# A change to a kernel

A Trainium2 kernel in raw Bass. Each change is traced through the code before it is run; then its result is given, and at the end why.

## The inputs

From the reference program:

~~~python
D_MODEL = 2048
BATCH = 1
SEQ = 256
DEPTH = 2
CHUNK = 64
N_MIXERS = 2
N_A = (DEPTH + N_MIXERS - 1) // N_MIXERS
N_B = DEPTH // N_MIXERS
A_HEADS = 16
A_HEAD_DIM = D_MODEL // A_HEADS
A_LEFT_CHUNKS = 8
A_PAD = A_LEFT_CHUNKS * CHUNK
A_BAND = (A_LEFT_CHUNKS + 1) * CHUNK
A_REL_CLIP = 128
B_HEADS = 8
B_QK_DIM = D_MODEL // (2 * B_HEADS)
B_V_DIM = 2 * B_QK_DIM
Q_BLOCK = 128
T5_BUCKETS = 32
T5_MAX_DIST = 128
D_FF = 4 * D_MODEL
EPS = 1e-6
NEG_INF = -1e30
kernel_name = "hybrid_chunkband_diffattn_sqrelu_trunk"
_drawn_inputs = setup_inputs
def setup_inputs(seed: int = 0) -> dict:
    key = jax.random.key(seed)
    ks = jax.random.split(key, 12)
    f32 = jnp.float32
    x = jax.random.normal(ks[0], (BATCH, SEQ, D_MODEL), f32)
    norm_g = 1.0 + 0.05 * jax.random.normal(ks[1], (DEPTH, 4, D_MODEL), f32)
    a_w_qkv = jax.random.normal(ks[2], (N_A, D_MODEL, 3 * D_MODEL), f32) * D_MODEL ** -0.5
    a_w_o = jax.random.normal(ks[3], (N_A, D_MODEL, D_MODEL), f32) * D_MODEL ** -0.5
    a_rel_bias = 0.5 * jax.random.normal(ks[4], (N_A, 2 * A_REL_CLIP + 1, A_HEADS), f32)
    b_w_qkv = jax.random.normal(ks[5], (N_B, D_MODEL, 3 * D_MODEL), f32) * D_MODEL ** -0.5
    b_w_o = jax.random.normal(ks[6], (N_B, D_MODEL, D_MODEL), f32) * D_MODEL ** -0.5
    b_lambda = 0.1 * jax.random.normal(ks[7], (N_B, 4, B_QK_DIM), f32)
    b_subln_g = 1.0 + 0.05 * jax.random.normal(ks[8], (N_B, B_V_DIM), f32)
    t5_bias = 0.5 * jax.random.normal(ks[9], (T5_BUCKETS, B_HEADS), f32)
    w_up = jax.random.normal(ks[10], (DEPTH, D_MODEL, D_FF), f32) * D_MODEL ** -0.5
    w_down = jax.random.normal(ks[11], (DEPTH, D_FF, D_MODEL), f32) * D_FF ** -0.5
    return {"x": x, "norm_g": norm_g, "a_w_qkv": a_w_qkv, "a_w_o": a_w_o,
            "a_rel_bias": a_rel_bias, "b_w_qkv": b_w_qkv, "b_w_o": b_w_o,
            "b_lambda": b_lambda, "b_subln_g": b_subln_g, "t5_bias": t5_bias,
            "w_up": w_up, "w_down": w_down}
def setup_inputs(seed=0):
    import zlib
    import numpy as np
    out = dict(_drawn_inputs(seed))
    spreads = {}
    factors = {}
    for name, (base, spread) in spreads.items():
        noise = np.random.default_rng([zlib.crc32(name.encode()), seed]).standard_normal(out[name].shape)
        drawn = base * np.exp(spread * noise) if base else spread * noise
        out[name] = jnp.asarray(drawn.astype(out[name].dtype))
    for name, factor in factors.items():
        out[name] = (out[name] * factor).astype(out[name].dtype)
    return out
~~~

## The kernel

This version passes the check below. Parts that the changes do not touch are left out, as marked.

~~~python
from contextlib import ExitStack
import math
import numpy as np
import concourse.bass as bass
from concourse import mybir
F32 = mybir.dt.float32
F32R = mybir.dt.float32r
ALU = mybir.AluOpType
ACT = mybir.ActivationFunctionType
AX_X = mybir.AxisListType.X
MULT, ADD, SUB, MAX = ALU.mult, ALU.add, ALU.subtract, ALU.max
P = 128
# ... lines 13 to 16 left out
NB = 512
SUBS = 8
SLOTS = 4
# ... lines 20 to 36 left out
def trunk_kernel(nc, x, norm_g, a_w_qkv, a_w_o, a_rel_bias, b_w_qkv, b_w_o, b_lambda,
                 b_subln_g, t5_bias, w_up, w_down, out):
    _, SEQ, D = x.shape
    DEPTH = norm_g.shape[0]
    F = w_up.shape[2]
    C = D // P
    T = SEQ // P
    A_HEADS = a_rel_bias.shape[2]
# ... lines 45 to 47 left out
    VB = b_subln_g.shape[1]
    GROUPS = F // D
# ... lines 50 to 52 left out
    assert (D, SEQ, T, C, DEPTH) == (2048, 256, 2, 16, 2) and A_HEADS == 16 and B_HEADS == 8 and VB == 256
    LOGW = SEQ + P
    QH = NB // P
    QUADS = D // NB
    BQ = QH // 2
    O = 3 * QUADS
    MLP = O + 4
# ... lines 60 to 67 stand in the diff
    ctx = ExitStack()
    with ctx:
        def sb(name, shape, dt=F32):
            return ctx.enter_context(nc.sbuf_tensor(name, shape, dt))
        def sem(name):
            return ctx.enter_context(nc.semaphore(name))
        raw = sb("raw", [P, SLOTS, 4, NB])
# ... lines 75 to 82 stand in the diff
              nc.sbuf_tensor("kT", [P, QH, SEQ], F32) as kT,
# ... lines 84 to 94 stand in the diff
        bias = sb("bias", [P, A_HEADS, SEQ])
# ... lines 96 to 102 stand in the diff
        lam = sb("lam", [P, 4, P])
        lamj = sb("lamj", [P, 2, P])
        lamd = sb("lamd", [P, 2])
        lame = sb("lame", [P, 2])
        neglam = sb("neglam", [P, 1])
        half_neg = sb("half_neg", [P, 2])
        ssy = sb("ssy", [P, T, 4])
        ssh = sb("ssh", [P, T, BLOCKS])
        ss = sb("ss", [P, T])
        var = sb("var", [P, T])
        rstd = sb("rstd", [P, T])
        rpre = sb("rpre", [P, T])
        rq = sb("rq", [P, T])
        rB = sb("rB", [P, SEQ])
        mx = sb("mx", [P, 2, 2])
# ... lines 118 to 124 stand in the diff
        hi_done = sem("hi_done")
        lo_done = sem("lo_done")
        sub_used = sem("sub_used")
        bank_free = [sem("bank0_free"), sem("bank1_free")]
        x_landed = [sem(f"x{n}_landed") for n in range(BLOCKS)]
        g_landed = [sem("g0_landed"), sem("g_landed")]
        gain_landed = sem("gain_landed")
        gain_used = sem("gain_used")
        y_squared = sem("y_squared")
# ... lines 134 to 140 left out
        half_done = sem("half_done")
        h_squared = sem("h_squared")
        var_done = sem("var_done")
        rstd_done = sem("rstd_done")
        h_done = sem("h_done")
# ... lines 146 to 157 stand in the diff
        maxed = sem("maxed")
        max_done = sem("max_done")
        probs_done = sem("probs_done")
        inverted = sem("inverted")
        weighed = sem("weighed")
# ... lines 163 to 171 left out
        o_split = sem("o_split")
# ... lines 173 to 179 left out
        o_w = [rows(a_w_o[0]), rows(b_w_o[0])]
# ... lines 181 to 186 left out
        def plans(l):
            loop = dict(LOOP[l], L_BANK=(PS[6], PS[6] if l == 0 else PS[7]), T_BANK=PS[7] if l == 0 else PS[6],
                        O=PS[7], X_BANK=PS[6])
            end = dict(TAIL[l], L_BANK=(PS[6], PS[7]), T_BANK=PS[4], O=PS[5], X_BANK=PS[4])
            return loop, end
        def heads0(l, a):
            return QH * a if l == 0 else A_HEADS + BQ * a
# ... lines 194 to 197 left out
        def _(sp):
            def load(w, u, chunk, col):
                for n in range(SLOTS):
                    sp.wait_ge(lo_done, 8 * u + 2 * n + 2)
                    sp.dma_start(raw[:, n, :, :], w[:, bass.ds(chunk + 4 * n, 4), bass.ds(col, NB)]
                                 ).then_inc(landed[n], 16)
            for l in range(DEPTH):
                u0 = l * PER_LAYER
# ... lines 206 to 213 stand in the diff
                    with sp.Fori(0, 4) as i:
                        load(down_w[l], u0 + MLP + 4 + 8 * g + i, g * C, i * NB)
            for n in range(BLOCKS):
                sp.wait_ge(h_done, 2 * BLOCKS * (2 * DEPTH - 1) + 2 * n + 2)
                sp.dma_start(out[0, :, n * NB:(n + 1) * NB].rearrange("(t p) d -> p t d", p=P),
                             h[:, :, n * NB:(n + 1) * NB]).then_inc(out_done, 16)
            sp.wait_ge(out_done, 16 * BLOCKS)
        @block.gpsimd
        def _(pool):
            def load_gain(n):
                if n:
                    pool.wait_ge(gain_used, 8 * n)
# ... lines 226 to 231 left out
            def spread_bias(n, heads):
                pool.dma_start(e_dram[n][0:heads, :, :],
                               erow[0:heads, :].unsqueeze(1).to_broadcast([heads, P, REL + 1])).then_inc(e_stored, 16)
# ... lines 235 to 286 left out
        def _(act):
            def split_hi(u, s):
                if s % 2 == 0:
                    act.wait_ge(landed[s // 2], 16 * u + 16)
                act.wait_ge(sub_used, 8 * u + s + 1)
                act.activation(w_hi[:, s % SLOTS, :, :], raw[:, s // 2, 2 * (s % 2):2 * (s % 2) + 2, :],
                               ACT.Copy).then_inc(hi_done, 1)
            def split_ahead(u, p):
                split_hi(u + (p + AHEAD) // SUBS, (p + AHEAD) % SUBS)
            def unit_done(u):
                act.wait_ge(sub_used, 8 * u + 8 + SLOTS)
            def xT_split(n, q):
                if q == 0 and n < 2:
                    act.wait_ge(g_landed[n], 16 if n == 0 else 16 * (2 * DEPTH - 1))
                act.wait_ge(tp_done, 8 * n + q + 1)
                for c in (2 * q, 2 * q + 1):
                    ins = act.activation(xT_hi[:, c, :], TURN[q % 4][:, (c % 2) * SEQ:(c % 2 + 1) * SEQ],
                                         ACT.Copy, scale=gcol[:, n, c:c + 1])
                ins.then_inc(xT_hi_done, 1)
            def h_squares(n, k):
                for t in range(T):
                    if n:
                        act.wait_ge(h_done, 2 * BLOCKS * (n - 1) + 2 * k + t + 1)
                    act.activation(y[:, t, k * NB:(k + 1) * NB], h[:, t, k * NB:(k + 1) * NB], ACT.Square,
                                   accum_out=ssh[:, t, k:k + 1]).then_inc(h_squared, 1)
            def enter(n):
                for q in range(3):
                    xT_split(n, q)
# ... lines 315 to 322 stand in the diff
                act.dma_start(h[:, :, n * NB:(n + 1) * NB], x[0, :, n * NB:(n + 1) * NB].rearrange(
                    "(t p) d -> p t d", p=P)).then_inc(x_landed[n], 16)
            split_hi(0, 0)
            for q in range(3):
                xT_split(0, q)
                if q < 2:
                    split_hi(0, q + 1)
            for l in range(DEPTH):
                u0 = l * PER_LAYER
                def attend_maps(plan, p, j0):
                    maps = 1 if l == 0 else 2
                    for hd in at(plan, "L", p):
                        for m in range(maps):
                            slot = maps * hd + m
                            act.wait_ge(max_done, j0 + slot + 1)
                            for t in range(T):
                                ins = act.activation(p_sb[:, slot, half_cols(t)], s_sb[:, slot % 2, half_cols(t)],
                                                     ACT.Exp, bias=nm[:, slot % 2, t:t + 1],
                                                     accum_out=rs[:, slot, t:t + 1])
                            ins.then_inc(probs_done, 1)
                def attend_heads(plan, p, n0, c0):
                    for hd in at(plan, "V", p):
                        n = n0 + hd
                        act.wait_ge(o_done, n + 1)
                        if l == 0:
                            act.activation(oh_hi[:, one(c0 + hd), :], plan["O"][:, 0:SEQ].unsqueeze(1), ACT.Copy
                                           ).then_inc(o_hi_done, 1)
                        else:
                            for t in range(T):
                                ins = act.activation(ojunk[:, t, :], plan["O"][:, t * VB:(t + 1) * VB], ACT.Square,
                                                     accum_out=ss[:, t:t + 1])
                            ins.then_inc(oss_done, 1)
                    for hd in at(plan, "X", p):
                        act.wait_ge(oT_done, n0 + hd + 1 - A_HEADS)
                        for e in range(VB // P):
                            ins = act.activation(oh_hi[:, one(c0 + 2 * hd + e), :],
                                                 plan["X_BANK"][:, e * SEQ:(e + 1) * SEQ].unsqueeze(1), ACT.Copy,
                                                 scale=gsubs[:, e:e + 1])
                        ins.then_inc(o_hi_done, 1)
                    for hd in at(plan, "T", p):
                        act.wait_ge(pT_done, n0 + hd + 1)
                        act.activation(pT_sb[:, hd % 2, :], plan["T_BANK"][:, 0:LOGW], ACT.Copy
                                       ).then_inc(pT_copied, 1)
                def quad(a, attending):
                    u = u0 + 3 * a
                    for p in range(3 * SUBS):
# ... lines 369 to 374 left out
                        if p == Q_OUT:
                            unit_done(u)
                            if attending:
                                act.wait_ge(logits_done, A_HEADS * l + QH * a)
                            act.activation(qT[:, 0:2, :], PS[0][:, :].rearrange("p (a b) -> p a b", a=2), ACT.Copy
                                           ).then_inc(bank_free[0], 1)
# ... lines 381 to 383 left out
                    act.activation(v[:, 0, :], PS[4][:, :], ACT.Copy, scale=rpre[:, 0:1]).then_inc(bank_free[0], 1)
                loop, end = plans(l)
                norms0 = 4 * l
                if l:
                    act.wait_ge(lam_done, 1)
                    act.activation(lame[:, :], lamd[:, :], ACT.Exp).then_inc(lame_done, 1)
# ... lines 390 to 422 stand in the diff
                            up_unit(g, i, k)
                def downs(g):
                    with act.Fori(0, 4) as i:
                        for p in range(SUBS):
                            split_ahead(u0 + MLP + 8 * g + 4 + i, p)
# ... lines 428 to 433 left out
                ups(GROUPS - 1)
                for n in range(4):
                    u = u0 + PER_LAYER - 4 + n
                    for p in range(SUBS):
                        if l < DEPTH - 1 or n < 3 or p + AHEAD < SUBS:
                            split_ahead(u, p)
                    for t in range(T):
# ... lines 441 to 447 stand in the diff
        @block.vector
        def _(dve):
            steps = [0]
            def step(ins):
                ins.then_inc(order, 1)
# ... lines 453 to 456 left out
            def split_lo(u, s):
                dve.wait_ge(hi_done, 8 * u + s + 1)
                dve.tensor_tensor(w_lo[:, s % SLOTS, :, :], raw[:, s // 2, 2 * (s % 2):2 * (s % 2) + 2, :],
                                  w_hi[:, s % SLOTS, :, :].bitcast(F32), SUB).then_inc(lo_done, 1)
            def split_ahead(u, p):
                split_lo(u + (p + AHEAD) // SUBS, (p + AHEAD) % SUBS)
            def unit_done(u):
                dve.wait_ge(sub_used, 8 * u + 8 + SLOTS)
            def power(width, n):
                dve.tensor_scalar(var[:, :], ss[:, :], 1.0 / width, EPS, MULT, ADD).then_inc(var_done, 1)
# ... lines 467 to 469 left out
            def xT_split(n, q):
                if q == 0 and n < 2:
                    dve.wait_ge(g_landed[n], 16 if n == 0 else 16 * (2 * DEPTH - 1))
                dve.wait_ge(xT_hi_done, 8 * n + q + 1)
                for c in (2 * q, 2 * q + 1):
                    ins = dve.scalar_tensor_tensor(
                        xT_lo[:, c, :], TURN[q % 4][:, (c % 2) * SEQ:(c % 2 + 1) * SEQ], gcol[:, n, c:c + 1],
                        xT_hi[:, c, :].bitcast(F32), MULT, SUB)
                ins.then_inc(xT_done, 1)
            def entering(n, p, last_block):
                if p == 0 and n:
# ... lines 481 to 494 stand in the diff
                    cols = slice(k * NB, (k + 1) * NB)
# ... lines 496 to 508 stand in the diff
                else:
                    xT_split(n + 1, 0)
                    update(n, 2, last_block)
                    xT_split(n + 1, 1)
                    xT_split(n + 1, 2)
# ... lines 514 to 520 stand in the diff
            for q in range(3):
                split_lo(0, q)
                xT_split(0, q)
            for l in range(DEPTH):
                u0 = l * PER_LAYER
                maps = 1 if l == 0 else 2
                heads = A_HEADS if l == 0 else B_HEADS
                loop, end = plans(l)
                if l:
                    dve.wait_ge(misc_landed, 32)
                    for n in range(2):
                        ins = dve.tensor_tensor_reduce(out=lamj[:, n, :], in0=lam[:, 2 * n, :], in1=lam[:, 2 * n + 1, :],
                                                       scale=1.0, scalar=0.0, op0=MULT, op1=ADD,
                                                       accum_out=lamd[:, n:n + 1])
                    ins.then_inc(lam_done, 1)
                    step(dve.tensor_scalar(gsubs[:, :], gsub[:, :], 1.0 - LAMBDA_INIT, None, MULT))
                def soft_max(j, hd, slot, logits):
# ... lines 538 to 542 left out
                    for n, t in enumerate((1, 0)):
                        dve.wait_ge(biased, 2 * j + n + 1)
                        ins = dve.reduce_max(mx[:, slot % 2, t:t + 1], s_sb[:, slot % 2, half_cols(t)], AX_X)
                    ins.then_inc(maxed, 1)
                    dve.wait_ge(maxed, j + 1)
                    dve.tensor_scalar(nm[:, slot % 2, :], mx[:, slot % 2, :], -1.0, None, MULT).then_inc(max_done, 1)
# ... lines 549 to 565 left out
                            ins = dve.tensor_scalar(on_sb[:, t, :], plan["O"][:, t * VB:(t + 1) * VB],
                                                    rstd[:, t:t + 1], None, MULT)
# ... lines 568 to 571 left out
                            dve.tensor_tensor(oh_lo[:, one(c0 + hd), :], plan["O"][:, 0:SEQ].unsqueeze(1),
                                              oh_hi[:, one(c0 + hd), :].bitcast(F32), SUB).then_inc(o_split, 1)
# ... lines 574 to 600 left out
                def quad(a, attending):
                    u = u0 + 3 * a
                    for p in range(3 * SUBS):
# ... lines 604 to 611 left out
                        if p == Q_OUT:
                            unit_done(u)
                            if attending:
                                dve.wait_ge(logits_done, A_HEADS * l + QH * a)
                            dve.tensor_copy(qT[:, 2:4, :], PS[1][:, :].rearrange("p (a b) -> p a b", a=2)
                                            ).then_inc(bank_free[1], 1)
                        if p == K_OUT:
                            unit_done(u + 1)
                            dve.wait_ge(bank_free[0], u + 1 + 3)
                            for b in range(2):
                                dve.tensor_tensor(kT[:, 2 * b:2 * b + 2, :],
                                                  PS[2 + b][:, :].rearrange("p (a b) -> p a b", a=2),
                                                  rB[:, :].unsqueeze(1).to_broadcast([P, 2, SEQ]), MULT
                                                  ).then_inc(bank_free[b], 1)
                    unit_done(u + 2)
                    dve.tensor_scalar(v[:, 1, :], PS[5][:, :], rpre[:, 1:2], None, MULT).then_inc(bank_free[1], 1)
                quad(0, False)
                dve.wait_ge(rq_done, 2 * l + 1)
                dve.wait_ge(bias_landed, 16 * (A_HEADS if l == 0 else A_HEADS + B_HEADS))
                mask = step(dve.memset(bias[0:CHUNK, 0:heads, SEQ - CHUNK:SEQ], NEG_INF))
                after(mask)
                if l:
                    dve.wait_ge(lame_done, 1)
                    after(step(dve.tensor_tensor(neglam[:, :], lame[:, 1:2], lame[:, 0:1], SUB)))
# ... lines 636 to 663 stand in the diff
                            entering(2 * l + 1, p, y_end)
# ... lines 665 to 689 stand in the diff
                            up_unit(g, i, k)
                def gained(n, dest):
                    for t in range(T):
                        dve.tensor_tensor(dest(t), y[:, t, n * NB:(n + 1) * NB], gain[:, n * NB:(n + 1) * NB], MULT
# ... lines 694 to 716 stand in the diff
                    u = u0 + PER_LAYER - 4 + n
                    for p in range(SUBS):
                        if l < DEPTH - 1 or n < 3 or p + AHEAD < SUBS:
                            split_ahead(u, p)
# ... lines 721 to 731 stand in the diff
                pe.wait_ge(lo_done, 8 * u + s + 1 + SUBS)
            def turned(u, s, pair, ready, need):
                take(u, s)
                pe.wait_ge(ready, need)
                for c in (2 * s, 2 * s + 1):
                    for m in range(4):
                        acc = PS[2 * pair + m // 2][:, (m % 2) * SEQ:(m % 2 + 1) * SEQ]
                        hi = w_hi[:, s % SLOTS, c % 2, m * P:(m + 1) * P]
                        lo = w_lo[:, s % SLOTS, c % 2, m * P:(m + 1) * P]
                        pe.matmul(acc, hi, xT_hi[:, c, :], start=(c == 0 and m % 2 == 0), stop=False,
                                  skip_group_check=True)
                        pe.matmul(acc, hi, xT_lo[:, c, :], start=False, stop=False, skip_group_check=True)
# ... lines 744 to 759 stand in the diff
                for b in range(2):
                    pe.wait_ge(bank_free[b], n + 3)
            def turn_h(n, q):
                if n:
                    pe.wait_ge(h_done, 2 * BLOCKS * (n - 1) + 2 * (q // 2) + 2)
                elif q % 2 == 0:
                    pe.wait_ge(x_landed[q // 2], 16)
                if q >= 4:
                    pe.wait_ge(xT_done, 8 * n + q - 3)
                for c in (2 * q, 2 * q + 1):
                    for t in range(T):
                        at_col = (c % 2) * SEQ + t * P
                        ins = pe.transpose(TURN[q % 4][:, at_col:at_col + P], h[:, t, c * P:(c + 1) * P], ident[:, :])
                ins.then_inc(tp_done, 1)
# ... lines 774 to 784 stand in the diff
            pe.wait_ge(ident_done, 2)
            for l in range(DEPTH):
                u0 = l * PER_LAYER
                maps = 1 if l == 0 else 2
                loop, end = plans(l)
                def attend(plan, p, j0, n0, u_free):
                    drain = plan is end
                    for hd in at(plan, "X", p):
                        pe.wait_ge(on_done, n0 + hd + 1 - A_HEADS)
                        if drain:
                            pe.wait_ge(pT_copied, n0 + 2)
                            if hd:
                                pe.wait_ge(o_split, A_HEADS + 2 * (n0 + hd - A_HEADS) + 1)
                        for e in range(VB // P):
                            for t in range(T):
                                ins = pe.transpose(plan["X_BANK"][:, e * SEQ + t * P:e * SEQ + (t + 1) * P],
                                                   on_sb[:, t, e * P:(e + 1) * P], ident[:, :])
                        ins.then_inc(oT_done, 1)
                    for hd in at(plan, "V", p):
# ... lines 804 to 806 left out
                        pT, acc = pT_sb[:, hd % 2, :], plan["O"]
                        if l == 0:
                            if drain and hd:
                                pe.wait_ge(o_split, n0 + hd + 1)
# ... lines 811 to 822 left out
                    for hd in at(plan, "T", p):
# ... lines 824 to 833 left out
                        ins.then_inc(pT_done, 1)
                    for hd in at(plan, "L", p):
                        if hd == 0:
                            banks_read(u_free - 1)
                        if hd == 0 if l == 0 else not drain or hd == 0:
                            pe.wait_ge(o_split, 1 + (n0 + hd if l == 0 else A_HEADS + 2 * (n0 + hd - A_HEADS)))
                        for m in range(maps):
                            slot = maps * hd + m
                            acc = plan["L_BANK"][slot % 2]
                            if drain and slot >= 2:
                                pe.wait_ge(max_done, j0 + slot - 1)
# ... lines 845 to 847 left out
                def quad(a, attending):
                    u = u0 + 3 * a
                    for p in range(3 * SUBS):
# ... lines 851 to 853 left out
                        if attending:
                            attend(loop, p, A_HEADS * l + QH * (a - 1), heads0(l, a - 1), u)
                        if s == 0:
                            banks_read(u + n - 2 if attending else u + n - 1 if n < 2 else u)
                        if n < 2:
                            turned(u + n, s, n, xT_done, 16 * l + s + 1)
                        else:
                            straight(u + n, s, n, xT_done, 16 * l + s + 1, xT_hi, xT_lo)
# ... lines 862 to 891 stand in the diff
                with pe.Fori(1, GROUPS) as g:
                    with pe.Fori(0, 2) as i:
                        for k in range(2):
                            up_unit(u0 + MLP + 8 * g + 2 * i + k, k)
                    downs(g)
# ... lines 897 to 914 left out
~~~

## The check

Each version is built for the chip and then run in the instruction-level simulator with its race detector on. The run must end, and the outputs must be finite and agree with the reference within bounds. A version can fail by a data race, a semaphore race, a deadlock, NaN or inf, wrong values, a read of memory that it has not written, or a refusal by the build. The simulator fills memory that was never written with NaN and refuses most reads of bytes that still belong to an earlier tile.

## Change 1, to the kernel above

~~~diff
--- before.py
+++ after.py
@@ -60,8 +60,11 @@
     PER_LAYER = MLP + 8 * GROUPS
     LOOP = [dict(L=[0, 4, 8, 12], N=[1, 5, 9, 13], T=[3, 7, 11, 15], V=[5, 9, 13, 17]),
             dict(L=[0, 10], N=[2, 12], T=[4, 14], V=[6, 16], W=[7, 17], X=[9, 19])]
-    TAIL = [dict(L=[0, 1, 3, 4], N=[1, 2, 4, 5], T=[2, 3, 5, 6], V=[3, 4, 6, 7]),
-            dict(L=[0, 2], N=[1, 3], T=[2, 4], V=[3, 5], W=[4, 6], X=[5, 7])]
+    TAIL = [dict(L=[0, 3, 5, 7], N=[1, 4, 6, 8], T=[2, 5, 7, 9], V=[4, 7, 9, 11]),
+            dict(L=[0, 4], N=[2, 6], T=[3, 7], V=[5, 9], W=[6, 10], X=[8, 12])]
+    O_ORDER = ([(0, s) for s in range(6)] + [(1, s) for s in range(6)] + [(0, 6), (0, 7), (1, 6), (1, 7)]
+               + [(n, s) for n in (2, 3) for s in range(SUBS)])
+    O_ENDS = [O_ORDER.index((n, SUBS - 1)) + 1 for n in range(4)]
     Q_OUT, K_OUT = 14, 16
     AHEAD = 3
     BLOCKS = D // NB
@@ -75,8 +78,8 @@
         w_hi = sb("w_hi", [P, SLOTS, 2, NB], F32R)
         w_lo = sb("w_lo", [P, SLOTS, 2, NB], F32R)
         h = sb("h", [P, T, D])
-        xT_hi = sb("xT_hi", [P, C, SEQ], F32R)
-        xT_lo = sb("xT_lo", [P, C, SEQ], F32R)
+        xT = sb("xT", [P, C, 2, SEQ], F32R)
+        xT_hi, xT_lo = xT[:, :, 0, :], xT[:, :, 1, :]
         oh_hi = sb("oh_hi", [P, C, SEQ], F32R)
         oh_lo = sb("oh_lo", [P, C, SEQ], F32R)
         with (nc.sbuf_tensor("qT", [P, QH, SEQ], F32) as qT,
@@ -84,11 +87,15 @@
               nc.sbuf_tensor("v", [P, T, NB], F32) as v,
               nc.sbuf_tensor("s_sb", [P, 2, LOGW], F32) as s_sb,
               nc.sbuf_tensor("p_sb", [P, QH, LOGW], F32) as p_sb,
-              nc.sbuf_tensor("ojunk", [P, T, VB], F32) as ojunk):
+              nc.sbuf_tensor("ojunk", [P, T, VB], F32) as ojunk,
+              nc.sbuf_tensor("on_sb", [P, T, VB], F32) as on_sb):
             pass
         y = sb("y", [P, T, D])
-        rl = sb("rl", [P, 2, NB])
-        sq = sb("sq", [P, 2, NB])
+        rl = sb("rl", [P, 4, SEQ])
+        sq = sb("sq", [P, 4, SEQ])
+        cross = sb("cross", [P, 4, SEQ])
+        ybank = [rl[:, 2 * t:2 * t + 2, :].rearrange("p a b -> p (a b)") for t in range(T)]
+        sbank = [sq[:, 2 * t:2 * t + 2, :].rearrange("p a b -> p (a b)") for t in range(T)]
         pT_sb = sb("pT_sb", [P, 2, LOGW])
         gain = sb("gain", [P, D])
         gcol = sb("gcol", [P, 2 * DEPTH, C])
@@ -96,7 +103,6 @@
         erow = sb("erow", [A_HEADS, REL + 1])
         table = sb("table", [A_HEADS, 2 * CLIP + 1])
         table5 = sb("table5", [B_HEADS, BUCKETS])
-        on_sb = sb("on_sb", [P, T, VB])
         ident = sb("ident", [P, P])
         gsub = sb("gsub", [P, VB // P])
         gsubs = sb("gsubs", [P, VB // P])
@@ -118,7 +124,8 @@
         nm = sb("nm", [P, 2, 2])
         rs = sb("rs", [P, QH, 2])
         ri = sb("ri", [P, QH, 2])
-        PS = [ctx.enter_context(nc.psum_tensor(f"bank{n}", [P, NB], F32)) for n in range(8)]
+        banks = ctx.enter_context(nc.psum_tensor("banks", [P, 8, NB], F32))
+        PS = [banks[:, n, :] for n in range(8)]
         TURN = PS[4:8]
         e_dram = [nc.dram_tensor(f"e{n}_dram", [A_HEADS, P, REL + 1], F32, kind="Internal").ap() for n in range(2)]
         landed = [sem(f"raw_landed{n}") for n in range(SLOTS)]
@@ -146,12 +153,13 @@
         rq_done = sem("rq_done")
         rB_done = sem("rB_done")
         rB_copied = sem("rB_copied")
+        cross_done = sem("cross_done")
+        summed = sem("summed")
         relu_done = sem("relu_done")
         tp_done = sem("tp_done")
         xT_hi_done = sem("xT_hi_done")
         xT_done = sem("xT_done")
         sq_done = sem("sq_done")
-        hid_hi_done = sem("hid_hi_done")
         hid_done = sem("hid_done")
         logits_done = sem("logits_done")
         biased = sem("biased")
@@ -206,8 +214,12 @@
                 with sp.Fori(0, QUADS) as a:
                     for n in range(3):
                         load(qkv_w[l], u0 + 3 * a + n, 0, a * NB + n * D)
-                with sp.Fori(0, 4) as i:
-                    load(o_w[l], u0 + O + i, 0, i * NB)
+                for k in range(0, len(O_ORDER), 2):
+                    n, s = O_ORDER[k]
+                    slot = k // 2 % SLOTS
+                    sp.wait_ge(lo_done, 8 * (u0 + O) + k + 2)
+                    sp.dma_start(raw[:, slot, :, :], o_w[l][:, 2 * s:2 * s + 4, n * NB:(n + 1) * NB]
+                                 ).then_inc(landed[slot], 16)
                 with sp.Fori(0, GROUPS) as g:
                     with sp.Fori(0, 4) as i:
                         load(up_w[l], u0 + MLP + 8 * g + i, 0, g * D + i * NB)
@@ -315,8 +327,8 @@
             def entering(n, p):
                 if 1 <= p <= 5:
                     xT_split(n, p + 2)
-                if 3 <= p <= 6:
-                    h_squares(n, p - 3)
+                if 1 <= p <= 4:
+                    h_squares(n, p - 1)
             act.sem_inc(sub_used, SLOTS)
             act.sem_inc(bank_free[0], 3)
             for n in range(BLOCKS):
@@ -390,33 +402,33 @@
                 quad(0, False)
                 with act.Fori(1, QUADS) as a:
                     quad(a, True)
-                for n in range(4):
-                    u = u0 + O + n
-                    for p in range(SUBS):
-                        split_ahead(u, p)
-                        if n == 0:
-                            attend_heads(end, p, heads0(l, QUADS - 1), QH * (QUADS - 1))
-                            attend_maps(end, p, A_HEADS * l + QH * (QUADS - 1))
-                    unit_done(u)
-                    for t in range(T):
-                        act.wait_ge(gain_used, 16 * l + 2 * n + t + 1)
-                        if n:
-                            act.wait_ge(y_squared, 16 * l + 2 * (n - 1) + t + 1)
-                        act.activation(rl[:, t, :], PS[2 * (n % 2) + t][:, :], ACT.Square,
-                                       accum_out=ssy[:, t, n:n + 1]).then_inc(y_squared, 1)
+                for p in range(len(O_ORDER) + 1):
+                    for n in range(4):
+                        if O_ENDS[n] == p:
+                            act.wait_ge(sub_used, 8 * (u0 + O) + p + SLOTS)
+                            for t in range(T):
+                                if n:
+                                    act.wait_ge(y_squared, 16 * l + 2 * (n - 1) + t + 1)
+                                if t:
+                                    act.wait_ge(gain_used, 16 * l + 2 * n + 1)
+                                act.activation(ybank[t], PS[2 * (n % 2) + t], ACT.Square, accum_out=ssy[:, t, n:n + 1]
+                                               ).then_inc(y_squared, 1)
+                    if p < len(O_ORDER):
+                        split_ahead(u0 + O, p)
+                        attend_heads(end, p, heads0(l, QUADS - 1), QH * (QUADS - 1))
+                        attend_maps(end, p, A_HEADS * l + QH * (QUADS - 1))
                 enter(2 * l + 1)
                 def up_unit(g, i, k, first=False):
-                    u, m = u0 + MLP + 8 * g + 2 * i + k, 8 * GROUPS * l + 8 * g + 4 * i + 2 * k
+                    u, m = u0 + MLP + 8 * g + 2 * i + k, 4 * GROUPS * l + 4 * g + 2 * i + k
                     for p in range(SUBS):
                         split_ahead(u, p)
                         if first:
                             entering(2 * l + 1, p)
-                    for b in range(2):
-                        act.wait_ge(relu_done, m + b + 1)
-                        c = bass.ds(8 * i + 4 * k + 2 * b, 2)
-                        act.activation(oh_hi[:, c, :], rl[:, b, :].rearrange("p (a b) -> p a b", a=2), ACT.Square
-                                       ).then_inc(hid_hi_done, 1)
-                        act.activation(sq[:, b, :], rl[:, b, :], ACT.Square).then_inc(sq_done, 1)
+                    unit_done(u)
+                    act.activation(cross[:, :, :], banks[:, 4 * k:4 * k + 4, SEQ:NB], ACT.Copy).then_inc(cross_done, 1)
+                    act.wait_ge(relu_done, m + 1)
+                    act.activation(oh_hi[:, bass.ds(8 * i + 4 * k, 4), :], rl[:, :, :], ACT.Square)
+                    act.activation(sq[:, :, :], rl[:, :, :], ACT.Square).then_inc(sq_done, 1)
                 def ups(g):
                     with act.Fori(0, 2) as i:
                         for k in range(2):
@@ -441,7 +453,7 @@
                         act.wait_ge(bank_free[t], u + 1 + 3)
                         if n:
                             act.wait_ge(y_squared, 16 * l + 8 + 2 * (n - 1) + t + 1)
-                        act.activation(rl[:, t, :], y[:, t, n * NB:(n + 1) * NB], ACT.Square,
+                        act.activation(ybank[t], y[:, t, n * NB:(n + 1) * NB], ACT.Square,
                                        accum_out=ssy[:, t, n:n + 1]).then_inc(y_squared, 1)
                 if l < DEPTH - 1:
                     enter(2 * l + 2)
@@ -481,14 +493,14 @@
                     update(n - 1, 3, last_block)
                 if 1 <= p <= 5:
                     xT_split(n, p + 2)
-                if p == 7:
+                if p == 6:
                     dve.wait_ge(h_squared, 2 * BLOCKS * (n + 1))
                     after(step(dve.reduce_sum(ss[:, :], ssh[:, :, :], AX_X)))
                     power(D, norm_index(2 * n))
                     dve.tensor_scalar(rq[:, :], rpre[:, :], SCALE, None, MULT).then_inc(rq_done, 1)
             def spread_rstd(n):
                 dve.wait_ge(rB_done, n + 1)
-                dve.tensor_copy(rB[:, :], TURN[0][:, 0:SEQ]).then_inc(rB_copied, 1)
+                dve.tensor_copy(rB[:, :], TURN[3][:, 0:SEQ]).then_inc(rB_copied, 1)
                 dve.wait_ge(rB_copied, n + 1)
             def update(n, k, last_block):
                 for t in range(T):
@@ -496,13 +508,16 @@
                     src = y[:, t, cols] if k < BLOCKS - 1 else last_block(t)
                     dve.scalar_tensor_tensor(h[:, t, cols], src, rstd[:, t:t + 1], h[:, t, cols], MULT, ADD
                                              ).then_inc(h_done, 1)
-            def post_norm(n, last_block, final=False):
+            def post_norm(n, last_block, final=False, last_gained=None):
                 dve.wait_ge(y_squared, 8 * (n + 1))
                 after(step(dve.reduce_sum(ss[:, :], ssy[:, :, :], AX_X)))
                 power(D, norm_index(2 * n + 1))
-                dve.wait_ge(gain_used, 8 * (n + 1))
+                dve.wait_ge(gain_used, 8 * n + 6)
                 for k in range(2):
                     update(n, k, last_block)
+                if last_gained:
+                    last_gained()
+                dve.wait_ge(gain_used, 8 * (n + 1))
                 if final:
                     update(n, 2, last_block)
                     update(n, 3, last_block)
@@ -514,7 +529,7 @@
             def y_end(t):
                 return y[:, t, (BLOCKS - 1) * NB:D]
             def sq_end(t):
-                return sq[:, t, :]
+                return sbank[t]
             dve.sem_inc(lo_done, SUBS)
             dve.sem_inc(bank_free[1], 3)
             dve.sem_inc(o_split, 1)
@@ -636,28 +651,31 @@
                     after(step(dve.tensor_scalar(neglam[:, :], neglam[:, :], LAMBDA_INIT, None, SUB)))
                 with dve.Fori(1, QUADS) as a:
                     quad(a, True)
-                for n in range(4):
-                    u = u0 + O + n
-                    for p in range(SUBS):
-                        split_ahead(u, p)
-                        if n == 0:
-                            a = QUADS - 1
-                            attend(end, p, A_HEADS * l + QH * a, heads0(l, a), (QH // maps) * a, QH * a)
-                    if n == 0:
+                for p in range(len(O_ORDER) + 1):
+                    if p == O_ENDS[0]:
                         if l == 0:
                             dve.wait_ge(max_done, A_HEADS)
                             dve.sem_inc(bias_used, 1)
                         dve.wait_ge(gain_landed, 16 * (2 * l + 1))
-                    unit_done(u)
-                    for t in range(T):
-                        dve.tensor_tensor(y[:, t, n * NB:(n + 1) * NB], PS[2 * (n % 2) + t][:, :],
-                                          gain[:, n * NB:(n + 1) * NB], MULT).then_inc(gain_used, 1)
-                    for t in range(T):
-                        dve.wait_ge(y_squared, 16 * l + 2 * n + t + 1)
-                        dve.sem_inc(bank_free[t], 1)
+                    for n in range(4):
+                        if O_ENDS[n] == p:
+                            dve.wait_ge(sub_used, 8 * (u0 + O) + p + SLOTS)
+                            for t in (1, 0):
+                                if t == 0:
+                                    dve.wait_ge(y_squared, 16 * l + 2 * n + 1)
+                                dve.tensor_tensor(y[:, t, n * NB:(n + 1) * NB], PS[2 * (n % 2) + t],
+                                                  gain[:, n * NB:(n + 1) * NB], MULT).then_inc(gain_used, 1)
+                            for t in range(T):
+                                dve.wait_ge(gain_used, 16 * l + 2 * n + 2 - t)
+                                dve.wait_ge(y_squared, 16 * l + 2 * n + t + 1)
+                                dve.sem_inc(bank_free[t], 1)
+                    if p < len(O_ORDER):
+                        split_ahead(u0 + O, p)
+                        a = QUADS - 1
+                        attend(end, p, A_HEADS * l + QH * a, heads0(l, a), (QH // maps) * a, QH * a)
                 post_norm(2 * l, y_end)
                 def up_unit(g, i, k, first=False):
-                    u, m = u0 + MLP + 8 * g + 2 * i + k, 8 * GROUPS * l + 8 * g + 4 * i + 2 * k
+                    u, m = u0 + MLP + 8 * g + 2 * i + k, 4 * GROUPS * l + 4 * g + 2 * i + k
                     for p in range(SUBS):
                         split_ahead(u, p)
                         if first:
@@ -665,25 +683,24 @@
                     if first:
                         spread_rstd(2 * l + 1)
                     unit_done(u)
+                    dve.wait_ge(cross_done, m + 1)
+                    dve.tensor_tensor(cross[:, :, :], banks[:, 4 * k:4 * k + 4, 0:SEQ], cross[:, :, :], ADD
+                                      ).then_inc(summed, 1)
+                    dve.wait_ge(summed, m + 1)
                     for b in range(2):
-                        dve.scalar_tensor_tensor(rl[:, b, :].rearrange("p (a b) -> p a b", a=2),
-                                                 PS[2 * k + b][:, :].rearrange("p (a b) -> p a b", a=2), 0.0,
-                                                 rB[:, :].unsqueeze(1).to_broadcast([P, 2, SEQ]), MAX, MULT
-                                                 ).then_inc(relu_done, 1)
-                    for b in range(2):
-                        dve.wait_ge(relu_done, m + b + 1)
                         dve.sem_inc(bank_free[b], 1)
-                    for b in range(2):
-                        dve.wait_ge(sq_done, m + b + 1)
-                        dve.tensor_tensor(oh_lo[:, bass.ds(8 * i + 4 * k + 2 * b, 2), :],
-                                          sq[:, b, :].rearrange("p (a b) -> p a b", a=2),
-                                          oh_hi[:, bass.ds(8 * i + 4 * k + 2 * b, 2), :].bitcast(F32), SUB
-                                          ).then_inc(hid_done, 1)
-                def add_unit(u, n, k):
+                    dve.scalar_tensor_tensor(rl[:, :, :], cross[:, :, :], 0.0,
+                                             rB[:, :].unsqueeze(1).to_broadcast([P, 4, SEQ]), MAX, MULT
+                                             ).then_inc(relu_done, 1)
+                    dve.wait_ge(sq_done, m + 1)
+                    c = bass.ds(8 * i + 4 * k, 4)
+                    dve.tensor_tensor(oh_lo[:, c, :], sq[:, :, :], oh_hi[:, c, :].bitcast(F32), SUB
+                                      ).then_inc(hid_done, 1)
+                def add_unit(u, n, pair):
                     unit_done(u)
                     for t in range(T):
                         dve.tensor_tensor(y[:, t, bass.ds(n * NB, NB)], y[:, t, bass.ds(n * NB, NB)],
-                                          PS[2 * k + t][:, :], ADD).then_inc(bank_free[t], 1)
+                                          banks[:, 2 * pair + t, :], ADD).then_inc(bank_free[t], 1)
                 def ups(g):
                     with dve.Fori(0, 2) as i:
                         for k in range(2):
@@ -694,23 +711,20 @@
                                           ).then_inc(gain_used, 1)
                 for n in range(4):
                     up_unit(0, n // 2, n % 2, n == 0)
-                with dve.Fori(0, 2) as i:
-                    for k in range(2):
-                        u = u0 + MLP + 4 + 2 * i + k
+                for n in range(4):
+                    u = u0 + MLP + 4 + n
+                    for p in range(SUBS):
+                        split_ahead(u, p)
+                    unit_done(u)
+                    for t in range(T):
+                        dve.tensor_copy(y[:, t, n * NB:(n + 1) * NB], PS[2 * n + t]).then_inc(bank_free[t], 1)
+                with dve.Fori(1, GROUPS - 1) as g:
+                    ups(g)
+                    for n in range(4):
+                        u = u0 + MLP + 8 * g + 4 + n
                         for p in range(SUBS):
                             split_ahead(u, p)
-                        unit_done(u)
-                        for t in range(T):
-                            dve.tensor_copy(y[:, t, bass.ds((2 * i + k) * NB, NB)], PS[2 * k + t][:, :]
-                                            ).then_inc(bank_free[t], 1)
-                with dve.Fori(1, GROUPS - 1) as g:
-                    ups(g)
-                    with dve.Fori(0, 2) as i:
-                        for k in range(2):
-                            u = u0 + MLP + 8 * g + 4 + 2 * i + k
-                            for p in range(SUBS):
-                                split_ahead(u, p)
-                            add_unit(u, 2 * i + k, k)
+                        add_unit(u, n, n)
                 ups(GROUPS - 1)
                 dve.wait_ge(gain_landed, 16 * (2 * l + 2))
                 for n in range(4):
@@ -721,11 +735,10 @@
                     if n:
                         dve.wait_ge(y_squared, 16 * l + 8 + 2 * n)
                         gained(n - 1, lambda t: y[:, t, (n - 1) * NB:n * NB])
-                    add_unit(u, n, n % 2)
+                    add_unit(u, n, n)
                 for t in range(T):
                     dve.wait_ge(bank_free[t], u0 + PER_LAYER + 3)
-                gained(3, sq_end)
-                post_norm(2 * l + 1, sq_end, l == DEPTH - 1)
+                post_norm(2 * l + 1, sq_end, l == DEPTH - 1, lambda: gained(3, sq_end))
         @block.tensor
         def _(pe):
             def take(u, s):
@@ -744,16 +757,29 @@
                         ins = pe.matmul(acc, lo, xT_hi[:, c, :], start=False, stop=(c == C - 1),
                                         skip_group_check=True)
                 ins.then_inc(sub_used, 1)
-            def straight(u, s, pair, ready, need, hi, lo):
+            def turned_wide(u, s, k, ready, need):
                 take(u, s)
+                pe.wait_ge(ready, need)
+                for c in (2 * s, 2 * s + 1):
+                    for m in range(4):
+                        hi = w_hi[:, s % SLOTS, c % 2, m * P:(m + 1) * P]
+                        lo = w_lo[:, s % SLOTS, c % 2, m * P:(m + 1) * P]
+                        pe.matmul(PS[4 * k + m], hi, xT[:, c, :, :].rearrange("p a b -> p (a b)"), start=(c == 0),
+                                  stop=False, skip_group_check=True)
+                        ins = pe.matmul(PS[4 * k + m][:, 0:SEQ], lo, xT_hi[:, c, :], start=False, stop=(c == C - 1),
+                                        skip_group_check=True)
+                ins.then_inc(sub_used, 1)
+            def straight(u, s, pair, ready, need, hi, lo, turn=None):
+                slot = (s if turn is None else turn) % SLOTS
+                take(u, s if turn is None else turn)
                 pe.wait_ge(ready, need)
                 for c in (2 * s, 2 * s + 1):
                     for t in range(T):
                         acc = PS[2 * pair + t][:, :]
                         tok = slice(t * P, (t + 1) * P)
-                        pe.matmul(acc, hi[:, c, tok], w_hi[:, s % SLOTS, c % 2, :], start=(c == 0), stop=False)
-                        pe.matmul(acc, hi[:, c, tok], w_lo[:, s % SLOTS, c % 2, :], start=False, stop=False)
-                        ins = pe.matmul(acc, lo[:, c, tok], w_hi[:, s % SLOTS, c % 2, :], start=False,
+                        pe.matmul(acc, hi[:, c, tok], w_hi[:, slot, c % 2, :], start=(c == 0), stop=False)
+                        pe.matmul(acc, hi[:, c, tok], w_lo[:, slot, c % 2, :], start=False, stop=False)
+                        ins = pe.matmul(acc, lo[:, c, tok], w_hi[:, slot, c % 2, :], start=False,
                                         stop=(c == C - 1))
                 ins.then_inc(sub_used, 1)
             def banks_read(n):
@@ -774,11 +800,11 @@
             def entering(n, p):
                 for q in range(3) if p == 0 else [p + 2] if p <= 5 else []:
                     turn_h(n, q)
-                if p == 8:
+                if p == 7:
                     pe.wait_ge(rstd_done, norms[n] + 1)
                     pe.wait_ge(xT_done, 8 * (n + 1))
                     for t in range(T):
-                        ins = pe.matmul(TURN[0][:, t * P:(t + 1) * P], rpre[:, t:t + 1].to_broadcast([P, P]),
+                        ins = pe.matmul(TURN[3][:, t * P:(t + 1) * P], rpre[:, t:t + 1].to_broadcast([P, P]),
                                         ident[:, :], start=True, stop=True)
                     ins.then_inc(rB_done, 1)
             norms = [0, 2, 4, 6 + B_HEADS]
@@ -862,30 +888,28 @@
                 quad(0, False)
                 with pe.Fori(1, QUADS) as a:
                     quad(a, True)
-                for n in range(4):
-                    u = u0 + O + n
-                    for s in range(SUBS):
-                        if n == 0:
-                            a = QUADS - 1
-                            attend(end, s, A_HEADS * l + QH * a, heads0(l, a), u0 + O)
-                        if s == 0:
-                            banks_read(u - 2 if n == 0 else u - 1)
-                        straight(u, s, n % 2, o_split, 16 * l + 2 * s + 3, oh_hi, oh_lo)
+                for p, (n, s) in enumerate(O_ORDER):
+                    a = QUADS - 1
+                    attend(end, p, A_HEADS * l + QH * a, heads0(l, a), u0 + O)
+                    if s == 0:
+                        banks_read(u0 + O + n - (2 if n < 2 else 1))
+                    straight(u0 + O, s, n % 2, o_split, 16 * l + 2 * s + 3, oh_hi, oh_lo, turn=p)
                 def up_unit(u, k, enter=None):
                     for s in range(SUBS):
                         if enter is not None:
                             entering(2 * l + 1, SUBS * enter + s)
                         if s == 0:
                             banks_read(u - 1)
-                        turned(u, s, k, xT_done, 16 * l + 8 + s + 1)
+                            if enter:
+                                pe.wait_ge(rB_copied, 2 * l + 2)
+                        turned_wide(u, s, k, xT_done, 16 * l + 8 + s + 1)
                 def downs(g):
-                    with pe.Fori(0, 2) as i:
-                        for k in range(2):
-                            u = u0 + MLP + 8 * g + 4 + 2 * i + k
-                            for s in range(SUBS):
-                                if s == 0:
-                                    banks_read(u - 1)
-                                straight(u, s, k, hid_done, 8 * GROUPS * l + 8 * g + s + 1, oh_hi, oh_lo)
+                    for n in range(4):
+                        u = u0 + MLP + 8 * g + 4 + n
+                        for s in range(SUBS):
+                            if s == 0:
+                                banks_read(u - 1)
+                            straight(u, s, n, hid_done, 4 * GROUPS * l + 4 * g + s // 2 + 1, oh_hi, oh_lo)
                 for n in range(4):
                     up_unit(u0 + MLP + n, n % 2, n if n < 2 else None)
                 downs(0)
~~~

### Trace

1. The hunks, in order.
   - TAIL positions stretch (last V at 11, last X at 12). O_ORDER interleaves O units 0 and 1. O_ENDS is new.
   - xT_hi and xT_lo become views of one `xT`. `on_sb` moves into the aliased group. rl and sq become [P,4,SEQ]. `cross`, ybank and sbank are new.
   - PSUM becomes one tensor with PS as views. `cross_done` and `summed` are added; `hid_hi_done` goes.
   - SP: O loads follow O_ORDER in pairs.
   - ACT: h_squares move to p 1..4, O ends are rewritten, and up_unit copies the cross half and squares four chunks.
   - DVE: the norm moves to p=6, rB is read from TURN[3], and `last_gained` is new. O ends, up_unit and the down banks change.
   - PE: turned_wide, straight with `turn`, rB matmul at p=7, `rB_copied` wait, down pairs 0..3.

2. Is there room? Bytes per partition: raw 32768, w_hi+w_lo 32768, h 16384, xT 32768, oh pair 32768, y 16384, rl+sq+cross 12288, pT_sb 3072, gain 8192, gcol 256, bias 16384, table+table5 1156, ident 512, lam+lamj 3072, rB 1024. With about 240 of small tensors this is about 210040, plus erow. The limit is about 212,800. REL is left out; distances over SEQ+P suggest about 1.5 KiB for erow, so about 211600. It is tight but appears to fit.

3. What do the aliases cover? In KiB: qT 0-4, kT 4-8, v 8-12, s_sb 12-15, p_sb 15-21, ojunk 21-23, on_sb 23-25. Over them lie y 0-16, rl 16-20, sq 20-24, cross 24-28. O_ENDS computes to [14, 16, 24, 32]. The first y and rl writes come at p=14, after `wait_ge(sub_used, 8 * (u0 + O) + p + SLOTS)`, so PE has finished subs 0..13. The last attention position is 12, so PE reads of qT, v, p_sb and on_sb precede. DVE's writes of p_sb and on_sb precede PE's reads of them.

4. And into layer 1? Can qT (written at Q_OUT=14) meet y's late uses? `update(n - 1, 3, ...)` runs at p=0 from sq. ACT's junk squares into y run at p 1..4, and DVE waits `h_squared` at p=6 before its qT and kT writes. ACT itself waited h_done before those squares. on_sb over cross: ACT's cross write reached DVE through `cross_done`. Ordered.

5. O weights. SP for k=0: `lo_done >= 8(u0+O)+2`; with the initial 8 this means the pair 8 subs earlier is split. k=14: slot 3, needs +16, again subs up to 7 before sub 15. k=30: slot 3, +32. Each slot gets four loads, as four units need. Pairs share n and start at even s, so `2 * s:2 * s + 4` covers both subs. PE takes `turn=p`, and `slot` is p%4, the order ACT splits. p=31 splits sub 34, sub 2 of the next unit, continuing correctly.

6. Can PE wait for heads not yet made? Sub s needs o_split 16l+2s+3. Layer 0, s=5: 13, which is the seed plus 12 heads from the loop. p=12 (s=6) needs 15, heads 12 and 13, V at 4 and 7; p=13 needs 17, V at 9 and 11. Layer 1: s=6 needs 31, X at 8; s=7 at p=13 needs 33, X at 12. ACT at p=12 first splits sub 15, needing only subs 0..11, then serves X. No cycle. T at 7 precedes X at 8, satisfying `pT_copied, n0 + 2`. Some attention waits are left out.

7. O banks. n=0: banks_read(u0+O-2) covers the Q unit on banks 0,1. n=1: O-1 covers K on 2,3. n=2: O+1 covers O unit 0. n=3 covers O unit 1. Groups 0 and 1 lie in different banks, so interleaved starts do not clear each other.

8. Do ACT and DVE meet in a bank at an end? ACT reads the t=0 bank first while DVE reads t=1. DVE's t=0 waits y_squared 16l+2n+1, and ACT's t=1 waits gain_used 16l+2n+1. For n=0 these are 1 and 1, each met by the other's first read; for n=3, 7 and 7. Both first reads wait only on sub_used (ACT also on its own earlier square), so there is no cycle. bank_free[0] rises after gain_used 2n+2, bank_free[1] after 2n+1, each with its y_squared: both readers are covered.

9. Up unit 0 writes banks 0..3, yet `banks_read(u - 1)` covers only O unit 2; O unit 3 sits in banks 2,3. Suspicious. turned_wide also waits xT_done 16l+8+s+1. That increment follows post_norm, and DVE has by then waited gain_used 8 and y_squared 8 for this half-layer. The bank was fully read, so this closes.

10. Up unit 1 writes banks 4..7, where TURN and rB lie. PE's p=7 waits `xT_done, 8 * (n + 1)`, so all turns are read; rB goes to TURN[3]; `rB_copied, 2 * l + 2` guards unit 1. DVE's spread_rstd sits after its eight splits, which need only PE subs 0..6. PE at s=7 needs the norm, whose DVE part starts at p=6, after ACT's squares at p=4. The rstd helper is left out.

11. Later units: down n=0 (banks 0,1) needs up unit 2 read: units to u-2, yes. Down 2 (4,5) needs up unit 3, u-3. Next up 0 (0..3) needs downs 0,1; next up 1 needs down 3, which is its u-2. Layer-end turns write 4..7 after h_done, behind DVE's add_unit reads. V waits banks_read(u).

12. turned_wide values: columns 0..255 hold hi·xhi + lo·xhi, and 256..511 hold hi·xlo; `cross` adds them. start at c==0 covers the whole 512-column bank, and lo follows with start False. The upper half never gets stop=True, but the Trainium skill states that last_mm has no observable effect, and `skip_group_check=True` is set. 512 fp32 is one bank.

13. up_unit handshakes: m advances by one per unit, 4 per group, 16 per layer, matching one increment each. ACT's cross write waits unit_done, and its previous unit waited relu_done, so DVE's last cross read is over. DVE waits `summed` before rereading cross. DVE reads these banks only after cross_done, so the engines do not share a bank. oh_hi carries no increment, but the next ACT instruction raises sq_done, and the Trainium skill gives ScalarE as strict FIFO. rl is rewritten only after sq_done. Hidden need s//2+1 matches four chunks per unit. ACT and DVE may read several banks in one access, and DVE has one PSUM input.

14. h_squares earlier at n=0, with no x_landed wait: at p=1 ACT first waits tp_done for q=3 (block 1) then squares block 0; at p=4 it waits q=6 (block 3) then squares block 3. PE waited x_landed for each. Safe.

15. post_norm: gain_used 8n+6 is met by blocks 0..2, `gained(3)` adds two, and 8(n+1) follows before block 3. For O all eight are already in.

16. Weighing: no fault is established. The riskiest new access is up unit 0 writing banks 2,3 after O unit 3, closed by `pe.wait_ge(ready, need)` on xT_done. Residual doubt lies in the SBUF margin and left-out helpers. The forecast is a pass.

Verdict before the run: it passes the check (chance of passing: 83 in 100).

### Result

The version passed the check.

## Why change 1 passed

A near version failed with a data race:

~~~text
PsumBankConflict: PSUM bank conflict (core 0): PE WRITE(banks) and the earlier DVE READ(banks) both use PSUM bank 7, partitions 0-31, and nothing orders them: the earlier instruction is DVE instruction #358 and engine PE is only synchronized with DVE instructions through #355.
Prior Instruction I-3631 : DVE TensorCopy wait:S[rB_done]>=2 out=[dt.float32@rB_set:[[256, 128], [1, 256]]] in=[dt.float32@banks_set+3584:[[4096, 128], [1, 256]]]  update:S[rB_copied]++1
[cut]
~~~

From that version to this one:

~~~diff
--- before.py
+++ after.py
@@ -901,4 +901,6 @@
                         if s == 0:
                             banks_read(u - 1)
+                            if enter:
+                                pe.wait_ge(rB_copied, 2 * l + 2)
                         turned_wide(u, s, k, xT_done, 16 * l + 8 + s + 1)
                 def downs(g):
~~~

The place where the near version breaks is bank 7. At `p == 7`, inside up unit 0, PE puts the broadcast norm in `TURN[3]`, which is bank 7. DVE copies it out in `spread_rstd`, after its eight splits of that unit. Up unit 1 has k=1, so `turned_wide` writes `PS[4 * k + m]`, banks 4 to 7.

The older waits miss that copy. `banks_read(u - 1)` counts units only through u-2, which for up unit 1 is O unit 3. `xT_done` covers only the earlier splits of the turned banks. `take` waits on `lo_done`, whose split needed for sub 0 of up unit 1 precedes the copy.

The near version lacks `pe.wait_ge(rB_copied, 2 * l + 2)`. Its message names a PE write to bank 7 and the DVE TensorCopy I-3631, which waits `S[rB_done]>=2` and increments `rB_copied`; that is `spread_rstd(1)` in layer 0. PE was synchronized only through DVE #355, and the copy is #358. The PE instruction is not printed; it is likely up unit 1's first write to bank 7.

With the wait, n = 2l+1 makes the copy raise `rB_copied` to 2l+2, exactly the awaited value. `if enter` skips unit 0 (enter is 0), which writes banks 0 to 3, and applies at unit 1. The rule comes from the message; the Trainium skill's PSUM page likewise requires ordering two engines on one bank and quadrant.

The trace in hindsight. Step 10 decided it: it names `TURN[3]`, banks 4..7 and "`rB_copied, 2 * l + 2` guards unit 1", which the near version's message confirms. The last step ranked banks 2,3 after O unit 3 as riskiest; the demonstrated risk was bank 7. One sentence of step 8 is false: at O unit 0 DVE's first read waits not only on `sub_used` but also on `gain_landed`, and in layer 0 on `max_done`. The run ended, so neither wait closes a cycle and the step's conclusion stands.

Step 2 guessed `erow` because REL is not printed; the passing build settles that the space fits. Step 6 left some attention waits unseen and step 10 the norm helper; the run settles both for the checker. Step 13 uses ScalarE's strict FIFO to let `sq_done` cover the `oh_hi` write before it. The pass shows that the checker accepts this; on a chip it is not run.

To carry over. When a matmul widens to more PSUM banks, or a broadcast moves to another bank, list the last reader of each newly written bank and check that a wait covers that very read; a per-unit bank counter that lags by one unit may not.
